# A change to a kernel

A Trainium2 kernel in raw Bass. Each change is traced through the code before it is run; then its result is given, and at the end why.

## The inputs

From the reference program:

~~~python
D_MODEL = 1024
BATCH = 1
SEQ = 512
DEPTH = 1
PLE_DIM = 256
ATTN_HEADS = 8
ATTN_HEAD_DIM = 64
ATTN_WIDTH = ATTN_HEADS * ATTN_HEAD_DIM
Q_BLOCK = 128
CONV_WIDTH = ATTN_WIDTH
CONV_K = 3
N_BRANCH = 2
PEER_HEADS = 8
PEER_NKEYS = 128
PEER_N_EXPERTS = PEER_NKEYS * PEER_NKEYS
PEER_QDIM = 256
PEER_HALF = PEER_QDIM // 2
PEER_TOPK = 16
TOKEN_CHUNK = 128
EPS = 1e-6
IN_SIZES = [ATTN_WIDTH, ATTN_WIDTH, ATTN_WIDTH, ATTN_HEADS,
            CONV_WIDTH, CONV_WIDTH, CONV_WIDTH, D_MODEL, D_MODEL]
IN_TOTAL = sum(IN_SIZES)
IN_SPLITS = np.cumsum(IN_SIZES)[:-1].tolist()
kernel_name = "fox_shortconv_peer_hybrid"
_drawn_inputs = setup_inputs
def setup_inputs(seed: int = 0) -> dict:
    key = jax.random.key(seed)
    ks = jax.random.split(key, 20)
    D = D_MODEL
    f32 = jnp.float32
    nrm = lambda k, shape, s: jax.random.normal(k, shape, f32) * s
    return {
        "x": nrm(ks[0], (BATCH, SEQ, D), 1.0),
        "p": nrm(ks[1], (DEPTH, BATCH, SEQ, PLE_DIM), 1.0),
        "g_mix": 1.0 + nrm(ks[2], (DEPTH, D), 0.02),
        "w_in": nrm(ks[3], (DEPTH, D, IN_TOTAL), D ** -0.5),
        "b_f": jax.random.uniform(ks[4], (DEPTH, ATTN_HEADS), f32, 1.0, 6.0),
        "conv_w": nrm(ks[5], (DEPTH, CONV_K, CONV_WIDTH), CONV_K ** -0.5),
        "w_branch": nrm(ks[6], (DEPTH, N_BRANCH, ATTN_WIDTH, D), ATTN_WIDTH ** -0.5),
        "w_out": nrm(ks[7], (DEPTH, D, D), D ** -0.5),
        "g_ffn": 1.0 + nrm(ks[8], (DEPTH, D), 0.02),
        "w_peer_q": nrm(ks[9], (DEPTH, D, PEER_HEADS, PEER_QDIM), D ** -0.5),
        "peer_k1": nrm(ks[10], (DEPTH, PEER_HEADS, PEER_NKEYS, PEER_HALF), PEER_HALF ** -0.5),
        "peer_k2": nrm(ks[11], (DEPTH, PEER_HEADS, PEER_NKEYS, PEER_HALF), PEER_HALF ** -0.5),
        "peer_u": nrm(ks[12], (DEPTH, PEER_N_EXPERTS, D), D ** -0.5),
        "peer_v": nrm(ks[13], (DEPTH, PEER_N_EXPERTS, D), PEER_HEADS ** -0.5),
        "g_ple": 1.0 + nrm(ks[14], (DEPTH, D), 0.02),
        "w_ple_gate": nrm(ks[15], (DEPTH, D, D), D ** -0.5),
        "w_ple_proj": nrm(ks[16], (DEPTH, PLE_DIM, D), PLE_DIM ** -0.5),
        "g_final": 1.0 + nrm(ks[17], (D,), 0.02),
    }
def setup_inputs(seed=0):
    import zlib
    import numpy as np
    out = dict(_drawn_inputs(seed))
    spreads = {}
    factors = {'g_ple': 42.925, 'g_final': 8.249}
    for name, (base, spread) in spreads.items():
        noise = np.random.default_rng([zlib.crc32(name.encode()), seed]).standard_normal(out[name].shape)
        drawn = base * np.exp(spread * noise) if base else spread * noise
        out[name] = __import__('jax').numpy.asarray(drawn.astype(out[name].dtype))
    for name, factor in factors.items():
        out[name] = (out[name] * factor).astype(out[name].dtype)
    return out
~~~

## The kernel

This version passes the check below. Parts that the changes do not touch are left out, as marked.

~~~python
from contextlib import ExitStack
import concourse.bass as bass
from concourse import mybir
F32 = mybir.dt.float32
F32R = mybir.dt.float32r
BF16 = mybir.dt.bfloat16
U32 = mybir.dt.uint32
ALU = mybir.AluOpType
ACT = mybir.ActivationFunctionType
AX = mybir.AxisListType
P = 128
T = 512
TT = T // P
D = 1024
DC = D // P
HEADS = 8
PAIRS = HEADS // 2
HD = 64
# ... lines 19 to 21 left out
PH = 8
NK = 128
# ... lines 24 to 30 left out
UW = 1024
U_V = 0
U_MIX = U_V + 4
N_MIX = 5 * PAIRS
U_MERGE = U_MIX + N_MIX
N_MERGE = 3 * DC
U_OUT = U_MERGE + N_MERGE
U_PQ = U_OUT + DC
N_PQ = 2 * PH
U_DENSE = U_PQ + N_PQ
GB = 4
GROUPS = NK // GB
ROUTE_U = 24
GATE_U = 16
EARLY = (ROUTE_U + GATE_U * TT) // GB
U_GATE = U_DENSE + ROUTE_U
U_S0 = U_GATE + GATE_U * TT
U_V0 = U_S0 + GB
U_SV = U_V0 + GB * EARLY
U_PLE = U_DENSE + 2 * NK
N_UNITS = U_PLE + DC + 2
RAW = 4
SL = 8
# ... lines 54 to 62 left out
def peer_block_kernel(nc, xT, pT, stream, w_f, b_f, conv_w, gains, keysT, gate_dram, gelu_dram, outT):
    ctx = ExitStack()
    with ctx:
        def sb(name, shape, dt, where=ctx):
            return where.enter_context(nc.sbuf_tensor(name, shape, dt))
        def sem(name):
            return ctx.enter_context(nc.semaphore(name))
        x = sb("x", [P, DC, T], F32)
        hh = sb("hh", [P, DC, T], F32R)
        hl = sb("hl", [P, DC, T], F32R)
        raw = sb("raw", [P, RAW, UW], F32)
        wh = sb("wh", [P, SL, UW], F32R)
        wl = sb("wl", [P, SL, UW], F32R)
# ... lines 76 to 80 left out
        rstd = sb("rstd", [P, T], F32)
        mix = ExitStack()
        sq = sb("sq", [P, 2, T], F32, mix)
        hf = sb("hf", [P, 2, T], F32, mix)
# ... lines 85 to 92 left out
        probs = sq
        probsT = sb("probsT", [P, T], F32, att)
        c_in = hf[:, 1, :]
        cv = hf[:, 0, :]
# ... lines 97 to 113 left out
        mrg = ExitStack()
        merged = sb("merged", [P, DC, T], F32, mrg)
        sig_a = sb("sig_a", [P, 2, T], F32, mrg)
        sig_c = sb("sig_c", [P, 2, T], F32, mrg)
# ... lines 118 to 131 stand in the diff
        scores = sb("scores", [P, 2, TT, NK], F32, rs)
        cand = sb("cand", [P, PH, TOPK, TOPK], F32, rs)
        v12 = sb("v12", [P, TT, N_PQ, TOPK], F32, rs)
        i12 = sb("i12", [P, TT, N_PQ, TOPK], U32, rs)
        i12b = sb("i12b", [P, N_PQ, TOPK], BF16, rs)
# ... lines 137 to 148 left out
        rt.close()
# ... lines 150 to 157 left out
        sq2 = sb("sq2", [P, 2, T], F32, pl)
        hf2 = sb("hf2", [P, 2, T], F32, pl)
# ... lines 160 to 166 left out
        psum = [ctx.enter_context(nc.psum_tensor(f"bank{b}", [P, T], F32)) for b in range(8)]
        x_in = [sem(f"x_in{i}") for i in range(2)]
        const_in = sem("const_in")
        keys_in = sem("keys_in")
# ... lines 171 to 173 left out
        lo_done = sem("lo_done")
        unit_used = sem("unit_used")
        consts = sem("consts")
        consts2 = sem("consts2")
        sq_ready = sem("sq_ready")
        sq_used = sem("sq_used")
# ... lines 180 to 184 left out
        h_ready = sem("h_ready")
# ... lines 186 to 205 left out
        mg_out = sem("mg_out")
        mh_ready = sem("mh_ready")
        ml_ready = sem("ml_ready")
        wo_out = sem("wo_out")
        pq_out = sem("pq_out")
# ... lines 211 to 216 left out
        chT_out = sem("chT_out")
        hot_ready = sem("hot_ready")
        sc_used = sem("sc_used")
        hot_own = sem("hot_own")
# ... lines 221 to 227 stand in the diff
        gelu_done = sem("gelu_done")
        wcopy = sem("wcopy")
        rows_ready = sem("rows_ready")
        w_done = sem("w_done")
        wsplit = sem("wsplit")
        o_ready = sem("o_ready")
        o_out = sem("o_out")
        pp_split = sem("pp_split")
        ple_sig = sem("ple_sig")
        ple_out = sem("ple_out")
# ... lines 238 to 240 left out
        block = ctx.enter_context(nc.Block())
# ... lines 242 to 250 left out
        @block.sync
        def _(sp):
            for n in range(SL):
                if n >= RAW:
                    sp.wait_ge(lo_done, n - RAW + 1)
                sp.dma_start(raw[:, n % RAW, :], stream[n]).then_inc(raw_in[n % RAW], 16)
            with sp.Fori(1, N_UNITS // SL) as i:
                for u in range(SL):
                    sp.wait_ge(lo_done, SL * i + (u - RAW + 1))
                    sp.dma_start(raw[:, u % RAW, :],
                                 stream[bass.ds(SL * i + u, 1)].rearrange("o p w -> p (o w)")).then_inc(raw_in[u % RAW], 16)
            for n in range(N_UNITS // SL * SL, N_UNITS):
                sp.wait_ge(lo_done, n - RAW + 1)
# ... lines 264 to 268 left out
        @block.gpsimd
        def _(pool):
# ... lines 271 to 285 left out
            def low(u, unit):
                pool.wait_ge(hi_done, unit + 1)
                nc.gpsimd.tensor_tensor(wl[:, u, :], raw[:, u % RAW, :], wh[:, u, :].bitcast(F32),
                                        ALU.subtract).then_inc(lo_done, 1)
            for u in range(SL):
                low(u, u)
            with pool.Fori(1, N_UNITS // SL) as i:
                for u in range(SL):
                    low(u, SL * i + u)
            for n in range(N_UNITS // SL * SL, N_UNITS):
                low(n % SL, n)
        @block.tensor
        def _(pe):
            def three(out, ah, al, bh, bl, start, stop):
                nc.tensor.matmul(out, ah, bh, start=start, stop=False)
                nc.tensor.matmul(out, ah, bl, start=False, stop=False)
# ... lines 302 to 322 stand in the diff
                    pe.wait_ge(h_ready, c + 1)
                    for tt in range(TT):
                        cols = slice(tt * P, (tt + 1) * P)
                        wc = slice((c % 2) * CW, (c % 2 + 1) * CW)
                        last = three(psum[tt][:], hh[:, c, cols], hl[:, c, cols], wh[:, U_V + j, wc], wl[:, U_V + j, wc],
                                     c == 0, c == DC - 1)
                last.then_inc(unit_used, 1)
            for tt in range(TT):
                cols = slice(tt * P, (tt + 1) * P)
                for c in range(DC):
                    last = three(psum[4][:, tt * HEADS:(tt + 1) * HEADS], hh[:, c, cols], hl[:, c, cols],
                                 wf_h[:, c, :], wf_l[:, c, :], c == 0, c == DC - 1)
            last.then_inc(f_ready, 1)
            pe.wait_ge(v_out, 1)
            project(U_MIX, 0)
            project(U_MIX + 1, 1)
            pe.wait_ge(logf_ready, 1)
            for j in range(TT):
                last = nc.tensor.matmul(psum[5][0:HEADS, j * P:T], logf[:, j, :], tri[:, 0:T - j * P],
                                        start=j == 0, stop=j == TT - 1)
            last.then_inc(cum_ready, 1)
            def rows(e):
                return slice(0, HD + 2) if e == 0 else slice(0, P)
            def transposes(g):
# ... lines 347 to 350 left out
                for kj in range(qi + 1):
                    last = nc.tensor.transpose(psum[5][:, kj * P:(kj + 1) * P], probs[:, g % 2, kj * P:(kj + 1) * P], ident[:])
                last.then_inc(pT_ready, 1)
            def values(g):
# ... lines 355 to 359 left out
                for kj in range(qi + 1):
                    last = nc.tensor.matmul(psum[6 + pair % 2][HD * e:HD * (e + 1), qi * P:(qi + 1) * P],
                                            v_sb[:, kj, head * HD:(head + 1) * HD], probsT[:, kj * P:(kj + 1) * P],
                                            start=kj == 0, stop=kj == qi)
                last.then_inc(pv_done, 1)
            m = 2
            for pair in range(PAIRS):
                units = 5 if pair < PAIRS - 1 else 3
                steps = units * DC
                for s in range(2 * TT):
                    for k in range(steps * s // (2 * TT), steps * (s + 1) // (2 * TT)):
# ... lines 371 to 373 left out
                        last = project(U_MIX + mu, mu % 3, c, c + 1)
# ... lines 375 to 392 left out
            for dc in range(DC):
                n, b = U_MERGE + 3 * dc, 4 * (dc % 2)
                if dc >= 2:
                    pe.wait_ge(mg_out, dc - 1)
                elif dc == 0:
# ... lines 398 to 400 left out
                project(n, b)
                project(n + 1, b + 1)
                pe.wait_ge(lo_done, n + 3)
                if dc == 0:
                    pe.wait_ge(pair_out, PAIRS)
                    pe.wait_ge(exp_done, 2 * TT * PAIRS)
                for br, (bh, bl) in enumerate(((attn_h, attn_l), (conv_h, conv_l))):
                    for c in range(CC):
# ... lines 409 to 445 stand in the diff
                    if c == 0:
                        pe.wait_ge(lo_done, lo_needed)
                    cols = slice(c * P, (c + 1) * P)
                    last = three(psum[bank][:], wh[:, slot, cols], wl[:, slot, cols], hh[:, c, :], hl[:, c, :],
                                 c == 0, c == DC - 1)
                if c1 == DC:
                    last.then_inc(unit_used, 1)
# ... lines 453 to 456 left out
            pe.wait_ge(sc_out, N_PQ)
            for u in range(ROUTE_U):
# ... lines 459 to 461 left out
                if u < 2:
                    pe.wait_ge(pq_out, N_PQ)
                else:
                    pe.wait_ge(early_done, u - 1)
                block_scores(u % SL, U_DENSE + u + 1, u % 2)
            for tt in range(TT):
                if CHOSEN_AT[tt] == ROUTE_U:
                    chosen_transposed(tt)
            quads, share = P // QUAD, GATE_U * DC * QUAD // P
            def gates_of(i, first):
                for q in range(quads):
# ... lines 473 to 476 left out
                    for k in range(QUAD):
                        tok = q * QUAD % HB + k
                        for part in range(2):
                            last = nc.tensor.matmul(psum[2 + q % 4][:, k * NK:(k + 1) * NK], hot[:, batch % 2, 0, tok, :],
                                                    hot[:, batch % 2, 1 + part, tok, :], start=part == 0, stop=part == 1)
                    last.then_inc(quad_done, 1)
                    u, c = q * share // DC, q * share % DC
                    if c == 0:
                        pe.wait_ge(early_done, GATE_U * i + (ROUTE_U + u - 1))
                    block_scores(u % SL, U_GATE + GATE_U * i + (u + 1), u % 2, c, c + share)
# ... lines 487 to 490 left out
            def scores_of(first_slot, unit0, blocks_before):
                for j in range(GB):
                    if blocks_before is not None:
                        pe.wait_ge(w_done, blocks_before + (j + 1))
                    block_scores(first_slot + j, unit0 + (j + 1), j)
            def values_of(first_slot, unit0, parity, blocks, outs_before):
                pe.wait_ge(lo_done, unit0 + GB)
                pe.wait_ge(wsplit, blocks)
                for dc in range(DC):
                    if outs_before is not None or dc >= 4:
                        pe.wait_ge(o_out, (0 if outs_before is None else outs_before) + (dc - 3))
                    for j in range(GB):
                        last = three(psum[4 + dc % 4][:], wh[:, first_slot + j, dc * P:(dc + 1) * P],
                                     wl[:, first_slot + j, dc * P:(dc + 1) * P],
                                     act_h[:, parity, j, :], act_l[:, parity, j, :], j == 0, j == GB - 1)
                        if dc == DC - 1:
                            last.then_inc(unit_used, 1)
                    if dc < DC - 1:
                        last.then_inc(o_ready, 1)
            pe.wait_ge(quad_out, T // QUAD)
            pe.wait_ge(early_done, GB * EARLY)
            scores_of(U_S0 % SL, U_S0, None)
            values_of(U_V0 % SL, U_V0, 0, GB, None)
            values_of((U_V0 + GB) % SL, U_V0 + GB, 1, 2 * GB, DC)
            with pe.Fori(1, EARLY // 2) as i:
                for q in range(2):
                    values_of((U_V0 + GB * q) % SL, U_V0 + GB * q + 8 * i, q, GB * (1 + q) + 8 * i, DC * q + 16 * i)
            def turn_of(g, q, i):
                unit0 = U_SV + 2 * GB * (g + q - EARLY - 1)
                scores_of(U_SV % SL, unit0 + 16 * i, GB * (g + q - 1) + 8 * i)
                values_of((U_SV + GB) % SL, unit0 + GB + 16 * i, (g + q - 1) % 2, GB * (g + q) + 8 * i,
                          DC * (g + q - 1) + 16 * i)
            turn_of(EARLY + 1, 0, 0)
            with pe.Fori(0, (GROUPS - EARLY - 2) // 2) as i:
                for q in range(2):
# ... lines 526 to 550 stand in the diff
                act.dma_start(x[:, 4 * i:4 * i + 4, :], xT[4 * i:4 * i + 4].rearrange("c p t -> p c t")).then_inc(x_in[i], 16)
            for dst, src in ((gain, gains), (wf, w_f), (bfb, b_f), (convw, conv_w)):
                act.dma_start(dst[:], src).then_inc(const_in, 16)
            def high(n, turn=None):
                act.wait_ge(raw_in[n % RAW], 16 * (n // RAW + 1) if turn is None else turn)
                nc.scalar.activation(wh[:, n % SL, :], raw[:, n % RAW, :], ACT.Copy).then_inc(hi_done, 1)
            def next_high(n, i=None):
                if i is None:
                    if n + SL < N_UNITS:
                        act.wait_ge(unit_used, n + 1)
                        high(n + SL)
                else:
# ... lines 563 to 587 stand in the diff
                last = nc.scalar.activation(v_sb[:, tt, :], psum[tt][:], ACT.Copy)
            last.then_inc(v_out, 1)
            for n in range(4):
                next_high(U_V + n)
# ... lines 592 to 604 left out
            def mix_out(m):
                act.wait_ge(unit_used, U_MIX + m + 1)
# ... lines 607 to 619 left out
                for e in range(2):
                    r = slice(HD * e, HD * (e + 1))
                    last = nc.scalar.activation(dst[r, pair % 2, e, :], psum[m % 3][r, :], ACT.Copy, scale=scale)
                last.then_inc(mix_act, 1)
            mix_out(0)
            next_high(U_MIX)
            mix_out(1)
            next_high(U_MIX + 1)
# ... lines 628 to 636 left out
            for pair in range(PAIRS):
                units = 5 if pair < PAIRS - 1 else 3
                steps = units * DC
                for s in range(2 * TT):
                    for k in range(steps * s // (2 * TT), steps * (s + 1) // (2 * TT)):
# ... lines 642 to 646 left out
                        if k % DC == DC - 1:
                            next_high(U_MIX + mu)
# ... lines 649 to 660 left out
            for dc in range(DC):
                b = 4 * (dc % 2)
                for k, buf in enumerate((sig_a, sig_c)):
                    act.wait_ge(unit_used, U_MERGE + 3 * dc + k + 1)
                    if dc >= 2:
                        act.wait_ge(mg_out, dc - 1)
                    elif dc == 0:
                        act.wait_ge(pv_done, 2 * TT * PAIRS)
                        act.wait_ge(mix_dve, by_dve(len(MIX)))
                    nc.scalar.activation(buf[:, dc % 2, :], psum[b + k][:], ACT.Sigmoid).then_inc(sig_done, 1)
                    next_high(U_MERGE + 3 * dc + k)
                next_high(U_MERGE + 3 * dc + 2)
            for c in range(DC):
                if c == 0:
# ... lines 675 to 682 stand in the diff
                    act.wait_ge(sc_used, n - 1)
                nc.scalar.activation(scores[:, n % 2], psum[2 + n % 2][:].rearrange("p (t n) -> p t n", t=TT),
                                     ACT.Copy).then_inc(sc_out, 1)
            for n in range(N_PQ):
                act.wait_ge(unit_used, U_PQ + n + 1)
                if n >= 2:
                    act.wait_ge(sc_ready, n - 1)
                nc.scalar.activation(qT[:, n % 2, :], psum[n % 2][:], ACT.Copy).then_inc(pq_out, 1)
                next_high(U_PQ + n)
# ... lines 692 to 713 stand in the diff
                    chunk, k = divmod(q, GT // QUAD)
                    act.wait_ge(quad_done, quads * i + (q + 1))
                    if k == 0 and not (first and chunk < 2):
                        act.wait_ge(stage_out[chunk % 2], 32 * i + 16 * (chunk // 2))
                    nc.scalar.activation(stage[:, chunk % 2, :, QUAD * k:QUAD * (k + 1)].rearrange("p a t -> p t a"),
# ... lines 719 to 731 stand in the diff
                        dst = gate_dram[chunk] if first else gate_dram[bass.ds((P // GT) * i + chunk, 1)].rearrange("o b a t -> (o b) a t")
                        act.dma_start(dst, stage[:, chunk % 2]).then_inc(stage_out[chunk % 2], 16)
            gates_of(0, True)
            with act.Fori(1, TT) as i:
# ... lines 736 to 742 stand in the diff
                act.dma_start(gelu_in[:, parity], gelu_dram[blocks].rearrange("a b t -> b a t")).then_inc(gelu_back[parity], 16)
            def gelus(unit0, i=None):
                for j in range(GB):
                    act.wait_ge(unit_used, unit0 + (j + 1) if i is None else 16 * i + (unit0 + (j + 1)))
                    nc.scalar.activation(psum[j][:], psum[j][:], ACT.Gelu).then_inc(gelu_done, 1)
                    next_high(unit0 + j, None if i is None else (16, i))
            def highs_after(unit0, i=None):
                for j in range(GB):
                    next_high(unit0 + j, None if i is None else (16, i))
# ... lines 752 to 755 left out
            with act.Fori(0, (EARLY - 2) // 2) as i:
                for q in range(2):
# ... lines 758 to 760 left out
                    for j in range(GB):
                        next_high(U_V0 + GB * q + j, (8, i))
            for q in range(2):
                g = EARLY - 2 + q
                act.wait_ge(w_done, GB * (g + 1))
                load_gates(q, slice(GB * (g + 2), GB * (g + 3)))
                highs_after(U_V0 + GB * g)
            def turn_of(g, q, i):
                unit0 = U_SV + 2 * GB * (g + q - EARLY - 1)
                gelus(unit0, i)
                if i is None:
# ... lines 772 to 776 left out
                highs_after(unit0 + GB, i)
            turn_of(EARLY + 1, 0, None)
            with act.Fori(0, (GROUPS - EARLY - 2) // 2 - 1) as i:
                for q in range(2):
                    turn_of(EARLY + 2, q, i)
            for g in (GROUPS - 2, GROUPS - 1):
                unit0 = U_SV + 2 * GB * (g - EARLY - 1)
                gelus(unit0)
                if g == GROUPS - 2:
# ... lines 786 to 795 stand in the diff
                act.wait_ge(unit_used, U_PLE + 5 * (dc // 4) + dc % 4 + 2)
# ... lines 797 to 803 stand in the diff
            def mark(ins):
                chain[0] += 1
                ins.then_inc(dve_own, 1)
# ... lines 807 to 820 stand in the diff
                link(nc.vector.reciprocal(rstd[:], rstd[:]))
                if k == 3:
                    for c in range(DC):
                        nc.vector.scalar_tensor_tensor(out=outb[:, c, :], in0=x[:, c, :], scalar=gain[:, k, c:c + 1],
                                                       in1=rstd[:], op0=ALU.mult, op1=ALU.mult).then_inc(out_ready, 1)
                    return
                for c in range(DC + 1):
                    if c < DC:
                        if c >= 2:
                            dve.wait_ge(h_ready, DC * k + c - 1)
                        nc.vector.scalar_tensor_tensor(out=hfb[:, c % 2, :], in0=x[:, c, :], scalar=gain[:, k, c:c + 1],
                                                       in1=rstd[:], op0=ALU.mult, op1=ALU.mult).then_inc(hf_ready, 1)
                    if c >= 1:
                        dve.wait_ge(hf_ready, DC * k + c)
                        dve.wait_ge(hh_ready, DC * k + c)
                        nc.vector.tensor_tensor(hl[:, c - 1, :], hfb[:, (c - 1) % 2, :], hh[:, c - 1, :].bitcast(F32),
                                                ALU.subtract).then_inc(h_ready, 1)
# ... lines 838 to 841 left out
            nc.vector.memset(qa[HD:HD + 2, :, 0, :], 1.0)
            nc.vector.memset(z[:, 0:TAPS - 1], 0.0)
            link(nc.vector.memset(ka[HD:HD + 2, :, 0, :], 1.0))
            dve.wait_ge(const_in, 64)
# ... lines 846 to 852 stand in the diff
            link(nc.vector.tensor_scalar(fe[:], fz[:], -1.0, None, ALU.mult))
            nc.vector.tensor_tensor(fa[:], fz[:], fe[:], ALU.max).then_inc(f_abs, 1)
            link(nc.vector.tensor_scalar(fz[:], fz[:], 0.0, None, ALU.min))
            dve.wait_ge(f_ln, 1)
# ... lines 857 to 860 left out
            def mix_out(m):
                kind, pair = MIX[m], (m - 2) // 5
                dve.wait_ge(unit_used, U_MIX + m + 1)
                if kind == "x":
# ... lines 865 to 868 left out
                    for tap in (1, 0):
                        link(nc.vector.scalar_tensor_tensor(out=cv, in0=z[:, tap:tap + T], scalar=convw[:, tap, pair:pair + 1],
                                                            in1=cv, op0=ALU.mult, op1=ALU.add))
# ... lines 872 to 876 left out
            def pair_done(pair):
                dve.wait_ge(pv_done, 2 * TT * (pair + 1))
                bank = psum[6 + pair % 2]
                link(nc.vector.tensor_copy(attn_h[:, pair, :], bank[:]))
                nc.vector.tensor_tensor(attn_l[:, pair, :], bank[:], attn_h[:, pair, :].bitcast(F32),
                                        ALU.subtract).then_inc(pair_out, 1)
            m = 2
            for pair in range(PAIRS):
                units = 5 if pair < PAIRS - 1 else 3
                steps = units * DC
                for s in range(2 * TT):
# ... lines 888 to 893 left out
                    bank = psum[3 + g % 2]
                    diag = bank[:, qi * P:(qi + 1) * P]
                    dve.wait_ge(logits_ready, g + 1)
                    link(nc.vector.tensor_tensor(diag, diag, mask[:], ALU.add))
                    nc.vector.tensor_reduce(nmax[:, g % 2:g % 2 + 1], bank[:, 0:(qi + 1) * P], AX.X, ALU.max,
# ... lines 899 to 907 left out
            for dc in range(DC):
                b = 4 * (dc % 2)
                dve.wait_ge(unit_used, U_MERGE + 3 * dc + 3)
# ... lines 911 to 913 left out
                nc.vector.tensor_tensor(merged[:, dc, :], sig_a[:, dc % 2, :], sig_c[:, dc % 2, :], ALU.add).then_inc(mg_out, 1)
            for c in range(DC):
                dve.wait_ge(mg_out, c + 1)
                dve.wait_ge(mh_ready, c + 1)
                nc.vector.tensor_tensor(hl[:, c, :], merged[:, c, :], hh[:, c, :].bitcast(F32), ALU.subtract).then_inc(ml_ready, 1)
# ... lines 919 to 925 stand in the diff
                    for k, (values, vals, idx) in enumerate(rows):
                        if step:
                            dve.wait_ge(dve_own, own[k])
                        half = slice(0, 8) if step < 3 else slice(8, 16)
                        if step in (0, 3):
                            mark(nc.vector.max(vals[:, half], values))
                        elif step in (1, 4):
                            mark(nc.vector.max_index(idx[:, half], vals[:, half], values))
                        else:
                            mark(nc.vector.match_replace(values, vals[:, half], values, MASKED))
                        own[k] = chain[0]
            for n in range(N_PQ):
# ... lines 938 to 941 left out
            for tt in range(TT):
                vv = v12[:, tt].rearrange("p (h s) k -> p h s k", s=2)
                link(nc.vector.tensor_tensor(cand[:], vv[:, :, 0, :].unsqueeze(3).to_broadcast([P, PH, TOPK, TOPK]),
                                             vv[:, :, 1, :].unsqueeze(2).to_broadcast([P, PH, TOPK, TOPK]), ALU.add))
# ... lines 946 to 957 left out
                for side in range(2):
                    if side == 0 and tt >= 2:
                        dve.wait_ge(chT_ready, 3 * (tt - 1))
                    elif side == 1:
# ... lines 962 to 967 left out
                    nc.vector.tensor_reduce(chosen[:, tt % 2, side, :], onehot[:], AX.X, ALU.add).then_inc(chosen_ready, 1)
                dve.wait_ge(gexp, tt + 1)
                link(nc.vector.tensor_reduce(gsum[:, 0, :], top[:], AX.X, ALU.add))
# ... lines 971 to 981 left out
            def one_hots(buf, batch, first):
# ... lines 983 to 986 left out
                first_key = hot[:, buf, 2].bitcast(F32)
                nc.vector.tensor_tensor(hot[:, buf, 2], keys_b, i1T[:, at].unsqueeze(2).to_broadcast([P, HB, NK]),
                                        ALU.is_equal).then_inc(hot_own, 1)
                nc.vector.tensor_tensor(hot[:, buf, 0], keys_b, i2T[:, at].unsqueeze(2).to_broadcast([P, HB, NK]), ALU.is_equal)
                dve.wait_ge(hot_own, 2 * batch + 1)
                nc.vector.tensor_tensor(hot[:, buf, 1], first_key,
                                        gT_h[:, at].bitcast(F32).unsqueeze(2).to_broadcast([P, HB, NK]), ALU.mult).then_inc(hot_own, 1)
                dve.wait_ge(hot_own, 2 * batch + 2)
                nc.vector.tensor_tensor(hot[:, buf, 2], first_key,
# ... lines 996 to 1001 left out
            def weigh(parity, blocks, gate_turn, early_turn, buffer_free):
                for j in range(GB):
                    if early_turn is None:
                        dve.wait_ge(gelu_done, blocks + (j + 1 - GB * EARLY))
# ... lines 1006 to 1008 left out
                    if j == 0:
                        dve.wait_ge(gate_in[parity], gate_turn)
                        if early_turn is not None:
                            dve.wait_ge(gelu_back[parity], early_turn)
                        if buffer_free is not None:
                            dve.wait_ge(unit_used, buffer_free)
                    nc.vector.tensor_tensor(wt[:, j % 2, :].rearrange("p (c t) -> p c t", c=CH),
                                            gelu.rearrange("p (c t) -> p c t", c=CH), gate[:, parity, :, j, :],
                                            ALU.mult).then_inc(w_done, 1)
                    dve.wait_ge(w_done, blocks + (j + 1))
                    nc.vector.tensor_copy(act_h[:, parity, j, :], wt[:, j % 2, :]).then_inc(wcopy, 1)
# ... lines 1020 to 1032 stand in the diff
            add_values(0, U_V0)
            with dve.Fori(0, (EARLY - 2) // 2) as i:
                for q in range(2):
                    g = 1 + q
                    weigh((g + 1) % 2, GB * (g + 1) + 8 * i, 16 * i + 32, 16 * i + 32, 8 * i + (U_V0 + GB * g))
                    add_values(SENT * g + 2 * SENT * i, U_V0 + GB * g + 8 * i)
            g = EARLY - 1
            weigh(0, GB * EARLY, 16 * (EARLY // 2 + 1), None, U_V0 + GB * g)
            add_values(SENT * g, U_V0 + GB * g)
            def turn_of(g, q, i):
                unit0 = U_SV + 2 * GB * (g + q - EARLY - 1)
                weigh((g + q) % 2, GB * (g + q) + 8 * i, 16 * ((g + q) // 2 + 1) + 16 * i, None, None)
                add_values(SENT * (g + q - 1) + 2 * SENT * i, unit0 + GB + 16 * i)
            turn_of(EARLY + 1, 0, 0)
# ... lines 1047 to 1064 stand in the diff
        return w.reshape(k // P, P, n // P, P).transpose(2, 1, 0, 3).reshape(n // P, P, -1)
    q, k, v, _, B, C, xc, ga, gc = np.split(w_in, np.cumsum([CW, CW, CW, HEADS, CW, CW, CW, D]), axis=1)
    vt = v.reshape(4, 2, P, CW).transpose(0, 2, 1, 3).reshape(4, P, UW)
    parts = {n: tiles(a) for n, a in (("q", q), ("k", k), ("C", C), ("x", xc), ("B", B))}
# ... lines 1069 to 1075 left out
    for dc in range(DC):
        units += [ga[dc], gc[dc], branches[dc]]
    units += list(tiles(w_out))
    units += list(tiles(w_peer_q.reshape(D, N_PQ * P)))
    u = peer_u.reshape(NK, NK, DC, P).transpose(0, 3, 2, 1).reshape(NK, P, UW)
    v = peer_v.reshape(NK, NK, D)
    group = [slice(GB * g, GB * g + GB) for g in range(GROUPS)]
    units += list(u[:GB * (EARLY + 1)])
    units += list(v[:GB * EARLY])
    for g in range(EARLY + 1, GROUPS):
# ... lines 1086 to 1088 left out
    emb = w_ple_proj.reshape(2, P, 2, 4, P).transpose(2, 1, 3, 0, 4).reshape(2, P, UW)
    for half in range(2):
        units += [emb[half]] + list(gate[4 * half:4 * half + 4])
    return np.stack(units)
def kernel(**inputs):
# ... lines 1094 to 1098 left out
    arrays = {
# ... lines 1100 to 1107 left out
        "keysT": np.stack([a["peer_k1"][0], a["peer_k2"][0]], axis=1).reshape(N_PQ, NK, P).transpose(2, 0, 1),
# ... lines 1109 to 1113 left out
    gelu_dram = nc.dram_tensor("gelu_dram", (GB * EARLY, P, T), F32, kind="Internal").ap()
    outT = nc.dram_tensor("outT", (DC, P, T), F32, kind="ExternalOutput").ap()
    peer_block_kernel(nc, gate_dram=gate_dram, gelu_dram=gelu_dram, outT=outT, **args)
    r = run_bass_kernel_spmd(nc, [arrays], core_ids=[0])
    return r.results[0]["outT"].reshape(D, T).T.reshape(1, T, D)
~~~

## The check

Each version is built for the chip and then run in the instruction-level simulator with its race detector on. The run must end, and the outputs must be finite and agree with the reference within bounds. A version can fail by a data race, a semaphore race, a deadlock, NaN or inf, wrong values, a read of memory that it has not written, or a refusal by the build. The simulator fills memory that was never written with NaN and refuses most reads of bytes that still belong to an earlier tile. The race detector takes semaphore waits and drains, with what follows from them, as order. Queue order serves between TensorE's matmuls and transposes, except in the row-tile case below; on another engine it does not order a compute instruction's write after an earlier compute instruction's read, whatever the distance. It also counts as data races, when nothing orders them, two engines on one PSUM bank and 32-partition quadrant, reads included; two matmuls from different row tiles of one tiling mode into one bank and quadrant; and two Pool instructions in which different Q7 cores both read or both write the same 16 partitions, the cores being counted from each operand's start partition. A wait on an engine's compute instruction covers its earlier compute instructions. Most reads of SBUF or PSUM bytes last written under another tensor's name are refused, padding included.

## Change 1, to the kernel above

~~~diff
--- before.py
+++ after.py
@@ -118,14 +118,14 @@
         mrg.close()
         mix.close()
         rt = ExitStack()
-        sq1 = sb("sq1", [P, 2, T], F32, rt)
-        hf1 = sb("hf1", [P, 2, T], F32, rt)
+        gout = sb("gout", [P, 4, T], F32, rt)
+        sq1 = gout[:, 0:2, :]
+        hf1 = gout[:, 2:4, :]
         i1T = sb("i1T", [P, T], F32, rt)
         i2T = sb("i2T", [P, T], F32, rt)
         gT = sb("gT", [P, T], F32, rt)
         gT_h = sb("gT_h", [P, T], F32R, rt)
         gT_l = sb("gT_l", [P, T], F32R, rt)
-        gout = sq1
         rs = ExitStack()
         keys = sb("keys", [P, N_PQ, NK], F32, rs)
         qT = hf1
@@ -221,7 +221,7 @@
         quad_done = sem("quad_done")
         quad_out = sem("quad_out")
         stage_out = [sem(f"stage_out{i}") for i in range(2)]
-        gelu_out = [sem(f"gelu_out{i}") for i in range(2)]
+        gelu_out = [sem(f"gelu_out{i}") for i in range(4)]
         early_done = sem("early_done")
         gelu_back = [sem(f"gelu_back{i}") for i in range(2)]
         gate_in = [sem(f"gate_in{i}") for i in range(2)]
@@ -302,21 +302,28 @@
                 return nc.tensor.matmul(out, al, bh, start=False, stop=stop)
             def w(part, n, c):
                 return part[:, n % SL, c * P:(c + 1) * P]
-            def project(n, bank, c0=0, c1=DC, h_from=None):
+            def project(n, bank, c0=0, c1=DC):
                 for c in range(c0, c1):
                     if c == 0:
                         pe.wait_ge(lo_done, n + 1)
-                    if h_from is not None:
-                        pe.wait_ge(h_ready, h_from + c + 1)
                     last = three(psum[bank][:], w(wh, n, c), w(wl, n, c), hh[:, c, :], hl[:, c, :], c == 0, c == DC - 1)
                 if c1 == DC:
                     last.then_inc(unit_used, 1)
                 return last
-            def norm_sums(k, sqb):
+            def project_pair(n, bank, chunks_ready, before):
+                pe.wait_ge(lo_done, n + 2)
+                for c in range(DC):
+                    pe.wait_ge(chunks_ready, before + c + 1)
+                    for k in range(2):
+                        last = three(psum[bank + k][:], w(wh, n + k, c), w(wl, n + k, c), hh[:, c, :], hl[:, c, :],
+                                     c == 0, c == DC - 1)
+                        if c == DC - 1:
+                            last.then_inc(unit_used, 1)
+            def norm_sums(k):
                 pe.wait_ge(sq_used, DC * (k + 1))
                 nc.tensor.matmul(psum[NORM_BANK[k]][:], ones[:], rstd[:], start=True, stop=True).then_inc(sum_ready, 1)
             pe.wait_ge(consts2, 5)
-            norm_sums(0, sq)
+            norm_sums(0)
             for j in range(4):
                 pe.wait_ge(lo_done, U_V + j + 1)
                 for c in (2 * j, 2 * j + 1):
@@ -409,37 +416,30 @@
                         last = three(psum[b + 2 + br][:], w(wh, n + 2, br * CC + c), w(wl, n + 2, br * CC + c),
                                      bh[:, c, :], bl[:, c, :], c == 0, c == CC - 1)
                 last.then_inc(unit_used, 1)
-            for dc in range(DC):
+            pe.wait_ge(mg_out, DC)
+            project_pair(U_OUT, 0, ml_ready, 0)
+            for dc in range(2, DC):
                 if dc >= 4:
                     pe.wait_ge(wo_out, dc - 3)
-                elif dc == 0:
-                    pe.wait_ge(mg_out, DC)
-                for c in range(DC):
-                    if c == 0:
-                        pe.wait_ge(lo_done, U_OUT + dc + 1)
-                    if dc == 0:
-                        pe.wait_ge(ml_ready, c + 1)
-                    n = U_OUT + dc
-                    last = three(psum[dc % 4][:], w(wh, n, c), w(wl, n, c), hh[:, c, :], hl[:, c, :], c == 0, c == DC - 1)
-                last.then_inc(unit_used, 1)
-            norm_sums(1, sq1)
-            pe.wait_ge(keys_in, 16)
+                project(U_OUT + dc, dc % 4)
+            norm_sums(1)
             def score(n):
                 pe.wait_ge(pq_out, n + 1)
+                if n == 0:
+                    pe.wait_ge(keys_in, 16)
                 if n >= 2:
                     pe.wait_ge(sc_out, n - 1)
                 for tt in range(TT):
                     last = nc.tensor.matmul(psum[2 + n % 2][:, tt * NK:(tt + 1) * NK], qT[:, n % 2, tt * P:(tt + 1) * P],
                                             keys[:, n, :], start=True, stop=True)
                 last.then_inc(sc_ready, 1)
-            for n in range(N_PQ):
-                if n == 0:
-                    pe.wait_ge(wo_out, DC)
-                if n >= 2:
-                    pe.wait_ge(pq_out, n - 1)
-                project(U_PQ + n, n % 2, h_from=DC if n == 0 else None)
-                if n >= 1:
-                    score(n - 1)
+            pe.wait_ge(wo_out, DC)
+            project_pair(U_PQ, 0, h_ready, DC)
+            score(0)
+            for n in range(2, N_PQ):
+                pe.wait_ge(pq_out, n - 1)
+                project(U_PQ + n, n % 2)
+                score(n - 1)
             score(N_PQ - 1)
             def block_scores(slot, lo_needed, bank, c0=0, c1=DC):
                 for c in range(c0, c1):
@@ -526,25 +526,26 @@
                     turn_of(EARLY + 2, q, i)
             values_of((U_PLE - GB) % SL, U_PLE - GB, (GROUPS - 1) % 2, NK, DC * (GROUPS - 1))
             pe.wait_ge(w_done, NK)
-            norm_sums(2, sq2)
             pe.wait_ge(pp_split, 4)
-            pe.wait_ge(o_out, DC * GROUPS)
             for half in range(2):
                 emb = U_PLE + 5 * half
                 pe.wait_ge(lo_done, emb + 1)
                 for k4 in range(4):
                     if half == 1:
                         pe.wait_ge(ple_out, k4 + 1)
+                    elif k4 >= 2:
+                        pe.wait_ge(o_out, DC * (GROUPS - 1) + k4 + 3)
                     for k in range(2):
                         last = three(psum[2 + k4][:], w(wh, emb, 2 * k4 + k), w(wl, emb, 2 * k4 + k),
                                      pt_h[:, k, :], pt_l[:, k, :], k == 0, k == 1)
                 last.then_inc(unit_used, 1)
-                for k4 in range(4):
-                    dc = 4 * half + k4
-                    if dc >= 2:
-                        pe.wait_ge(ple_out, dc - 1)
-                    project(emb + 1 + k4, dc % 2, h_from=2 * DC if dc == 0 else None)
-            norm_sums(3, sq2)
+                if half == 0:
+                    norm_sums(2)
+                    project_pair(emb + 1, 0, h_ready, 2 * DC)
+                for dc in range(2 if half == 0 else 4, 4 * half + 4):
+                    pe.wait_ge(ple_out, dc - 1)
+                    project(emb + 1 + dc % 4, dc % 2)
+            norm_sums(3)
         @block.scalar
         def _(act):
             for i in range(2):
@@ -563,25 +564,27 @@
                     step, i = i
                     act.wait_ge(unit_used, step * i + (n + 1))
                     high(n + SL, 16 * step // RAW * i + 16 * ((n + SL) // RAW + 1))
-            def norm(k, sqb, hfb, x_sem, x_base, ahead=None):
-                for c in range(DC):
-                    if ahead is not None:
-                        next_high(ahead + c)
-                    if c >= 2:
-                        act.wait_ge(sq_used, DC * k + c - 1)
-                    if k == 0:
-                        act.wait_ge(x_in[c // 4], 16)
-                    else:
-                        act.wait_ge(x_sem, x_base + c + 1)
-                    nc.scalar.activation(sqb[:, c % 2, :], x[:, c, :], ACT.Square).then_inc(sq_ready, 1)
+            def square(k, sqb, c):
+                if c >= 2:
+                    act.wait_ge(sq_used, DC * k + c - 1)
+                nc.scalar.activation(sqb[:, c % 2, :], x[:, c, :], ACT.Square).then_inc(sq_ready, 1)
+            def norm(k, hfb, highs=()):
                 act.wait_ge(var_ready, k + 1)
                 nc.scalar.activation(rstd[:], rstd[:], ACT.Sqrt).then_inc(std_ready, 1)
                 if k < 3:
                     for c in range(DC):
                         act.wait_ge(hf_ready, DC * k + c + 1)
                         nc.scalar.activation(hh[:, c, :], hfb[:, c % 2, :], ACT.Copy).then_inc(hh_ready, 1)
-            norm(0, sq, hf, None, 0)
-            for n in range(SL):
+                        for after, n in highs:
+                            if after == c:
+                                high(n)
+            for c in range(DC):
+                act.wait_ge(x_in[c // 4], 16)
+                square(0, sq, c)
+                if c in (3, 5):
+                    high(c // 2 - 1)
+            norm(0, hf, highs=((1, 2), (3, 3), (5, 4)))
+            for n in range(5, SL):
                 high(n)
             act.wait_ge(unit_used, U_V + 4)
             for tt in range(TT):
@@ -675,8 +678,12 @@
                     act.wait_ge(unit_used, U_OUT)
                 act.wait_ge(mg_out, c + 1)
                 nc.scalar.activation(hh[:, c, :], merged[:, c, :], ACT.Copy).then_inc(mh_ready, 1)
-            norm(1, sq1, hf1, wo_out, 0, ahead=U_OUT)
             act.dma_start(keys[:], keysT).then_inc(keys_in, 16)
+            for c in range(DC):
+                act.wait_ge(wo_out, c + 1)
+                square(1, sq1, c)
+                next_high(U_OUT + c)
+            norm(1, hf1)
             def score_out(n):
                 act.wait_ge(sc_ready, n + 1)
                 if n >= 2:
@@ -692,22 +699,22 @@
                 if n >= 1:
                     score_out(n - 1)
             score_out(N_PQ - 1)
-            def early_gelu(par, used, before):
+            def early_gelu(bank, buf, used, before):
                 act.wait_ge(unit_used, used)
                 if before is not None:
-                    act.wait_ge(gelu_out[par], before)
-                nc.scalar.activation(gout[:, par, :], psum[par][:], ACT.Gelu).then_inc(early_done, 1)
-            def store_gelu(par, done, block):
+                    act.wait_ge(gelu_out[buf], before)
+                nc.scalar.activation(gout[:, buf, :], psum[bank][:], ACT.Gelu).then_inc(early_done, 1)
+            def store_gelu(buf, done, block):
                 act.wait_ge(early_done, done)
-                act.dma_start(gelu_dram[block], gout[:, par, :]).then_inc(gelu_out[par], 16)
+                act.dma_start(gelu_dram[block], gout[:, buf, :]).then_inc(gelu_out[buf], 16)
             for u in range(ROUTE_U):
                 for tt in range(TT):
                     if EXP_AT[tt] == u:
                         act.wait_ge(top_ready, tt + 1)
                         nc.scalar.activation(top[:], top[:], ACT.Exp).then_inc(gexp, 1)
-                early_gelu(u % 2, U_DENSE + u + 1, 16 * (u // 2) if u >= 2 else None)
+                early_gelu(u % 2, u % 4, U_DENSE + u + 1, 16 * (u // 4) if u >= 4 else None)
                 next_high(U_DENSE + u)
-                store_gelu(u % 2, u + 1, u)
+                store_gelu(u % 4, u + 1, u)
             quads = P // QUAD
             def gates_of(i, first):
                 for q in range(quads):
@@ -719,13 +726,13 @@
                                          psum[2 + q % 4][:].rearrange("p (t a) -> p t a", t=QUAD), ACT.Copy).then_inc(quad_out, 1)
                     if q % (quads // GATE_U) == quads // GATE_U - 1:
                         u = q // (quads // GATE_U)
-                        early_gelu(u % 2, U_GATE + GATE_U * i + (u + 1),
-                                   16 * (ROUTE_U // 2) + 16 * (GATE_U // 2) * i + 16 * (u // 2))
+                        early_gelu(u % 2, u % 4, U_GATE + GATE_U * i + (u + 1),
+                                   16 * (ROUTE_U // 4) + 16 * (GATE_U // 4) * i + 16 * (u // 4))
                         if first:
                             next_high(U_GATE + u)
                         else:
                             next_high(U_GATE + u, (GATE_U, i))
-                        store_gelu(u % 2, GATE_U * i + (ROUTE_U + u + 1),
+                        store_gelu(u % 4, GATE_U * i + (ROUTE_U + u + 1),
                                    ROUTE_U + u if first else bass.ds(GATE_U * i + (ROUTE_U + u), 1))
                     if k == GT // QUAD - 1:
                         act.wait_ge(quad_out, quads * i + (q + 1))
@@ -736,7 +743,8 @@
                 gates_of(i, False)
             for par in range(2):
                 act.wait_ge(stage_out[par], 16 * (CH // 2))
-                act.wait_ge(gelu_out[par], 16 * (GB * EARLY // 2))
+            for buf in range(4):
+                act.wait_ge(gelu_out[buf], 16 * (GB * EARLY // 4))
             def load_gates(parity, blocks):
                 act.dma_start(gate[:, parity], gate_dram[:, :, blocks, :].rearrange("c b a t -> b c a t")).then_inc(gate_in[parity], 16)
             def load_gelus(parity, blocks):
@@ -786,10 +794,13 @@
                     act.wait_ge(w_done, GB * g)
                     load_gates((g + 1) % 2, slice(GB * (g + 1), GB * (g + 2)))
                 highs_after(unit0 + GB)
-            highs_after(U_PLE - GB)
             act.wait_ge(w_done, NK)
             act.dma_start(pt[:], pT).then_inc(p_in, 16)
-            norm(2, sq2, hf2, o_out, DC * (GROUPS - 1))
+            for c in range(DC):
+                act.wait_ge(o_out, DC * (GROUPS - 1) + c + 1)
+                square(2, sq2, c)
+            highs_after(U_PLE - GB)
+            norm(2, hf2)
             next_high(U_PLE)
             next_high(U_PLE + 1)
             for dc in range(DC):
@@ -797,7 +808,12 @@
                 if dc >= 2:
                     act.wait_ge(ple_out, dc - 1)
                 nc.scalar.activation(sg[:, dc % 2, :], psum[dc % 2][:], ACT.Sigmoid).then_inc(ple_sig, 1)
-            norm(3, sq2, None, ple_out, 0)
+                if dc >= 1:
+                    act.wait_ge(ple_out, dc)
+                    square(3, sq2, dc - 1)
+            act.wait_ge(ple_out, DC)
+            square(3, sq2, DC - 1)
+            norm(3, None)
         @block.vector
         def _(dve):
             chain = [0]
@@ -807,14 +823,14 @@
             def link(ins):
                 mark(ins)
                 dve.wait_ge(dve_own, chain[0])
-            def norm(k, sqb, hfb):
-                for c in range(DC):
-                    dve.wait_ge(sq_ready, DC * k + c + 1)
-                    if c == 0:
-                        nc.vector.tensor_copy(rstd[:], sqb[:, 0, :]).then_inc(sq_used, 1)
-                    else:
-                        dve.wait_ge(sq_used, DC * k + c)
-                        nc.vector.tensor_tensor(rstd[:], rstd[:], sqb[:, c % 2, :], ALU.add).then_inc(sq_used, 1)
+            def add_square(k, sqb, c):
+                dve.wait_ge(sq_ready, DC * k + c + 1)
+                if c == 0:
+                    nc.vector.tensor_copy(rstd[:], sqb[:, 0, :]).then_inc(sq_used, 1)
+                else:
+                    dve.wait_ge(sq_used, DC * k + c)
+                    nc.vector.tensor_tensor(rstd[:], rstd[:], sqb[:, c % 2, :], ALU.add).then_inc(sq_used, 1)
+            def norm(k, hfb):
                 dve.wait_ge(sum_ready, k + 1)
                 nc.vector.tensor_scalar(rstd[:], psum[NORM_BANK[k]][:], 1.0 / D, EPS, ALU.mult, ALU.add).then_inc(var_ready, 1)
                 dve.wait_ge(std_ready, k + 1)
@@ -846,7 +862,9 @@
             link(nc.vector.tensor_copy(wf_h[:], wf[:]))
             link(nc.vector.tensor_tensor(wf_l[:], wf[:], wf_h[:].bitcast(F32), ALU.subtract))
             nc.vector.memset(nmax[:], 0.0).then_inc(rows_ready, 1)
-            norm(0, sq, hf)
+            for c in range(DC):
+                add_square(0, sq, c)
+            norm(0, hf)
             dve.wait_ge(f_ready, 1)
             link(nc.vector.tensor_tensor(fz[:], psum[4][:, 0:TT * HEADS].rearrange("p (t h) -> p t h", t=TT),
                                          bfb[:].unsqueeze(1).to_broadcast([P, TT, HEADS]), ALU.add))
@@ -919,7 +937,10 @@
             for dc in range(DC):
                 dve.wait_ge(unit_used, U_OUT + dc + 1)
                 nc.vector.tensor_tensor(x[:, dc, :], psum[dc % 4][:], x[:, dc, :], ALU.add).then_inc(wo_out, 1)
-            norm(1, sq1, hf1)
+                if dc >= 1:
+                    add_square(1, sq1, dc - 1)
+            add_square(1, sq1, DC - 1)
+            norm(1, hf1)
             def best(rows):
                 own = [0] * len(rows)
                 for step in range(5):
@@ -1020,13 +1041,15 @@
                     dve.wait_ge(wcopy, blocks + (j + 1))
                     nc.vector.tensor_tensor(act_l[:, parity, j, :], wt[:, j % 2, :], act_h[:, parity, j, :].bitcast(F32),
                                             ALU.subtract).then_inc(wsplit, 1)
-            def add_values(outs, unit0):
+            def add_values(outs, unit0, squares=False):
                 for dc in range(DC):
                     if dc < DC - 1:
                         dve.wait_ge(o_ready, outs + (dc + 1))
                     else:
                         dve.wait_ge(unit_used, unit0 + GB)
                     nc.vector.tensor_tensor(x[:, dc, :], psum[4 + dc % 4][:], x[:, dc, :], ALU.add).then_inc(o_out, 1)
+                    if squares and dc >= 1:
+                        add_square(2, sq2, dc - 1)
             SENT = DC - 1
             weigh(0, 0, 16, 16, None)
             weigh(1, GB, 16, 16, None)
@@ -1047,18 +1070,22 @@
             with dve.Fori(0, (GROUPS - EARLY - 2) // 2) as i:
                 for q in range(2):
                     turn_of(EARLY + 2, q, i)
-            add_values(SENT * (GROUPS - 1), U_PLE - GB)
             dve.wait_ge(p_in, 16)
             for k in range(2):
                 nc.vector.tensor_copy(pt_h[:, k, :], pt[:, k, :]).then_inc(pp_split, 1)
                 dve.wait_ge(pp_split, 2 * k + 1)
                 nc.vector.tensor_tensor(pt_l[:, k, :], pt[:, k, :], pt_h[:, k, :].bitcast(F32), ALU.subtract).then_inc(pp_split, 1)
-            norm(2, sq2, hf2)
+            add_values(SENT * (GROUPS - 1), U_PLE - GB, squares=True)
+            add_square(2, sq2, DC - 1)
+            norm(2, hf2)
             for dc in range(DC):
                 dve.wait_ge(ple_sig, dc + 1)
                 link(nc.vector.tensor_tensor(upd[:, dc % 2, :], psum[2 + dc % 4][:], sg[:, dc % 2, :], ALU.mult))
                 nc.vector.tensor_tensor(x[:, dc, :], x[:, dc, :], upd[:, dc % 2, :], ALU.add).then_inc(ple_out, 1)
-            norm(3, sq2, None)
+                if dc >= 1:
+                    add_square(3, sq2, dc - 1)
+            add_square(3, sq2, DC - 1)
+            norm(3, None)
 def weight_stream(np, w_in, w_branch, w_out, w_peer_q, peer_u, peer_v, w_ple_gate, w_ple_proj):
     def tiles(w):
         k, n = w.shape
~~~

### Trace

1. Hunks in order.
- Allocation: `gout` [P,4,T] replaces `sq1` and `hf1`, which become its halves; `qT = hf1`.
- `gelu_out` grows from 2 to 4 semaphores.
- PE: `project_pair`; `norm_sums` loses its buffer; the V part is unchanged.
- PE: W_out and PQ start in pairs on banks 0 and 1; `keys_in` moves into `score(0)`.
- PE end: emb half 0 runs before `norm_sums(2)`, with new `o_out` waits.
- ACT: `square` is split from `norm`; the first highs are interleaved; the keys DMA moves earlier; early gelus use 4 buffers; `pt`, squares and `highs_after(U_PLE - GB)` are reordered; norm 3 squares join the PLE loop.
- DVE: `add_square` is interleaved in W_out, the last `add_values` and PLE; the pt split moves before the last `add_values`.

2. `gout` space and names. The old pair took 4+4 KiB and the new tensor takes 8 KiB, in the same place, so later addresses stay. Squares, normalized chunks, qT and gelus all write under the name `gout`. No cross-name read arises. Slices of it index as [P,2,T], as `qT[:, n % 2, ...]` needs.

3. Does an early gelu overwrite live qT? u=2 writes `gout[:,2]`, which is qT slot 0. ACT first waits `unit_used` U_DENSE+3, from a PE matmul issued after `score(15)`; that wait covers earlier PE reads. u=0 and 1 land on sq1, last read by the adds before `var_ready` 2, which ACT waited for. qT n=0 lands on hf1 slot 0: `unit_used` U_PQ+1 follows `h_ready` 16, hence all DVE reads and, through `hh_ready`, ACT's copies. Closed.

4. Gelu counts. u=4 waits `gelu_out[0]` >= 16, the store of u=0; u=23 waits `gelu_out[3]` >= 80, five stores. Gate u=0, i=0 waits 96: 24/4=6 stores. i=3, u=15 waits 96+192+48=336 on buffer 3; stores there so far are 6+12+3=21, 336. The final wait is 16*(88//4)=352, all 22. Each count is the complete set issued so far on that buffer, so several DMAs on one semaphore cannot satisfy it partially.

5. First highs. c=3 and c=5 give high(0) and high(1); norm adds 2, 3, 4; the tail adds 5 to 7. Order is 0..7. high(4) waits `raw_in[0]` >= 32, needing `lo_done` 1, which needs high(0), already issued. Pool's first lines are left out, but its `low(0)` needs only `hi_done` 1 in print.

6. W_out. `project_pair(U_OUT, 0, ml_ready, 0)` waits lo_done U_OUT+2; the merge highs reach U_OUT+7. Both banks consume chunk c after `ml_ready` c+1. `mg_out` 8 frees the merge banks. At c=7 the increments occur in unit order. dc=4 waits `wo_out` 1 for bank 0, dc=7 waits 4 for bank 3.

7. W_out cycle test. DVE at dc=1 adds x[1], then wants `sq_ready` 9; ACT square 0 needs only `wo_out` 1. ACT square 2 wants `sq_used` 9, given by add_square 0 at dc=1. A middle trip, dc=5: add_square 4 wants square 4, needing `wo_out` 5 and `sq_used` 11 (adds 0..2, done by dc=3). Last: add_square 7 follows `wo_out` 8. ACT's `next_high(U_OUT + c)` waits a unit already used. Nothing closes a loop. rstd's copy at k=1 follows the `hf_ready` 8 wait in norm 0.

8. Keys DMA now has no `wo_out` before it; does it land on `merged`? keys starts at gout 8 + five [P,T] buffers 10 = 18 KiB from the start of mix, and ends at 26 KiB. merged comes after mix's surviving buffers. sq and hf take 8 KiB, and attn_h/l and conv_h/l, alive with merged, take 4*8 = 32 KiB; lines 85 to 92 are left out, but in mix these reach 40 KiB. The DMA then falls on operands read by merge matmuls. ACT waited `unit_used` U_OUT before its first merged copy, covering them. The layout is not fully printed, but no printed line opposes this.

9. PQ. `project_pair(U_PQ, 0, h_ready, DC)` needs lo_done U_PQ+2, from next_high(U_OUT+1). PE n=2 waits `pq_out` 1 for bank 0, n=3 waits 2 for bank 1. ACT n=2 waits `sc_ready` 1 for qT slot 0. `score(0)` comes after `wo_out` 8, so banks 2 and 3 are free.

10. End of PE. `w_done` NK frees banks 0 to 3. k4=0,1 write banks 2,3; k4=2 writes bank 4 after `o_out` 248+5, the dc=4 add; k4=3 writes bank 5 after 248+6, the dc=5 add. Could `norm_sums(2)` destroy an emb bank? NORM_BANK is left out; in the passing version emb wrote banks 2 to 5 after `norm_sums(2)` without waiting for DVE's read, so a value of 2 to 5 would race there. The bank is among 0, 1, 6, 7. Banks 6 and 7 are freed by `sq_used` 24, and 0 and 1 are rewritten only after `h_ready` 17, which follows DVE's read.

11. End cycle test. DVE waits `p_in`; ACT issues pt after `w_done` NK, before any wait on the last value units. Then DVE adds, ACT squares on `o_out`, and `highs_after` waits U_PLE units. U_PLE to U_PLE+3 were raised by the preceding `highs_after(248 relative)`, enough for emb and the pair. U_PLE+4 to +7 follow after the squares, and +8, +9 after emb and the pair's first unit.

12. Do pt, pt_h, pt_l or sq2 land on `act_h`/`act_l` while PE still reads them? The former `unit_used` U_PLE gate before `pt` and sq2 is gone. Lines 150 to 157 and 160 to 166, holding the placements, are left out. sq2 and hf2 head the region; if gate and gelu input lie there, `w_done` NK frees them. DVE's own late wt read is covered before pt_l by the `pp_split` wait. This remains open on layout only; no printed line puts act buffers there.

13. PLE loop. ACT at dc=1 does sigmoid 1, waits `ple_out` 1, squares 0; DVE at dc=1 writes ple_out 2, then takes `sq_ready` 25. At dc=7 square 6 needs `sq_used` 29, adds 0..4, done by DVE dc=5. PE dc=2,3 wait ple_out 1,2; half 1 uses dc 4 to 7 with emb+1+dc%4, the right units. rstd's overwrite follows `hf_ready` 24.

14. Forecast: the printed counts close everywhere. The riskiest new access is the early write of pt and sq2, behind `act.wait_ge(w_done, NK)`; next the keys DMA, behind `act.wait_ge(unit_used, U_OUT)`. A pass is expected, with a data race by hidden overlay as the alternative.

Verdict before the run: it passes the check (chance of passing: 73 in 100).

### Result

The version passed the check.

## Why change 1 passed

A near version deadlocked:

~~~text
DeadlockException: Deadlock detected!
simulate(): machine quiescent with 43 timeline(s) still parked — deadlock:
  core 0 I-10820: parked on SemWait { wait: SyncWait { sync_type: semaphore, id: 114, ant_name: Some("sq_ready"), wait_mode: sem_ge_imm, wait_value: Some(17), wait_reg: None }, receive_overhead_ns: 7 }
  core 0 I-142: parked on SemWait { wait: SyncWait { sync_type: semaphore, id: 110, ant_name: Some("lo_done"), wait_mode: sem_ge_imm, wait_value: Some(333), wait_reg: None }, receive_overhead_ns: 0 }
[cut]
~~~

From that version to this one:

~~~diff
--- before.py
+++ after.py
@@ -797,8 +797,8 @@
             act.wait_ge(w_done, NK)
             act.dma_start(pt[:], pT).then_inc(p_in, 16)
-            highs_after(U_PLE - GB)
             for c in range(DC):
                 act.wait_ge(o_out, DC * (GROUPS - 1) + c + 1)
                 square(2, sq2, c)
+            highs_after(U_PLE - GB)
             norm(2, hf2)
             next_high(U_PLE)
~~~

The easiest place to break is the last value group, where the squares of norm 2 are now interleaved with `add_values(SENT * (GROUPS - 1), U_PLE - GB, squares=True)`. DVE adds x[0] and x[1], which brings `o_out` to 250, then `add_square(2, sq2, 0)` waits for `sq_ready` 17. That increment comes from ACT's first `square(2, sq2, c)`, which needs only `o_out` 249. It is issued before `highs_after(U_PLE - GB)`, so DVE goes on. PE at dc=6 gets its `o_out` 251, reaches dc=7 and raises `unit_used` to 325 through 328. `highs_after` then finds its counts.

The near version issued `highs_after(U_PLE - GB)` first. Its first wait is `unit_used` 325, which PE gives only at dc=7. PE stops at dc=6 for `o_out` 251, DVE stops for `sq_ready` 17, and ACT never reaches the square.

The message prints `sq_ready` 17, which is DVE's wait. It also prints `lo_done` 333, which is likely SP's wait before loading unit 336. The highs had reached only unit 331, hence `lo_done` 332. The parked ACT and PE waits are not identifiable in the cut message and follow from the code. The rule comes from the code: each queue issues in order, so a wait placed before an increment that it indirectly depends on closes a cycle.

On a chip. No chip run of this version is shown, and a pass in the simulator leaves that open.

The trace in hindsight. The forecast was right. Step 11 decided it, but only in a clause: it lists that "DVE adds, ACT squares on `o_out`" and never runs PE's `o_out` 251 wait at dc=6 against DVE's `sq_ready` 17.

Step 11 is false in two phrases. "`highs_after` waits U_PLE units": it waits `unit_used` 325 to 328, raised by units 324 to 327. "`highs_after(248 relative)`": the preceding call is `highs_after(320)`, which makes units 328 to 331.

Steps 8 and 12 rested on left-out allocations; "sq2 and hf2 head the region" is a guess. Step 10's norm bank was inferred. The pass settles these doubts for the checker only. Step 14 ranked the overlay above the cycle that the near version hit.

To carry over. When a consumer's waits are interleaved into a loop that frees PSUM banks, run the loop across all three engines. Check that no wait on the loop's last increment stands, on the helping engine's queue, before the work that the loop's early trips need.
